# A change to a kernel

A Trainium2 kernel in Tile. Each change is traced through the code before it is run; then its result is given, and at the end why.

## The inputs

From the reference program:

~~~python
D_MODEL = 2048
BATCH = 1
SEQ = 128
DEPTH = 1
DEC_BATCH = 1
DEC_SEQ = 256
PAST_LEN = 128
GRID_W = 64
HEAD_DIM = 128
N_HEADS_A = 8
W_A = N_HEADS_A * HEAD_DIM
GROUP_DIM = 128
N_GROUPS_F = 4
W_F = N_GROUPS_F * GROUP_DIM
N_GROUPS_C = 4
W_C = N_GROUPS_C * GROUP_DIM
CHUNK = 128
MAX_WIN_R = 8
WIN_C = 16
QBLK = 128
D_FF = 4 * D_MODEL
N_MOD = 6
IN_WIDTH = 3 * W_A + W_F + 2 * W_C + 3 * D_MODEL
RMS_EPS = 1e-6
kernel_name = "hybrid_natten_fnet_gmlp_diffusion_step"
_first_inputs = setup_inputs
_narrow_inputs = setup_inputs
~~~

The reference program's inputs, by name, type and shape:

~~~text
x_prompt: float32 [1, 128, 2048]
x_sample: float32 [1, 256, 2048]
cache_k: float32 [1, 1, 128, 8, 128]
cache_v: float32 [1, 1, 128, 8, 128]
c: float32 [1, 2048]
c_ctx: float32 [2048]
w_ada: float32 [1, 2048, 12288]
b_ada: float32 [1, 12288]
g_pre_mix: float32 [1, 2048]
g_post_mix: float32 [1, 2048]
g_pre_mlp: float32 [1, 2048]
g_post_mlp: float32 [1, 2048]
w_in: float32 [1, 2048, 10752]
rpb: float32 [1, 8, 15, 31]
g_sgu: float32 [1, 4, 128]
w_spatial: float32 [1, 4, 128, 128]
b_spatial: float32 [1, 4, 128]
w_br_a: float32 [1, 1024, 2048]
w_br_f: float32 [1, 512, 2048]
w_br_c: float32 [1, 512, 2048]
w_out: float32 [1, 2048, 2048]
w_mlp1: float32 [1, 2048, 8192]
w_mlp2: float32 [1, 8192, 2048]
~~~

## The kernel

This version passes the check below. Parts that the changes do not touch are left out, as marked.

~~~python
import math
from collections import deque
from contextlib import ExitStack
import numpy as np
import concourse.bass as bass
import concourse.tile as tile
from concourse import mybir
from concourse._compat import with_exitstack
from concourse.masks import make_identity
F32 = mybir.dt.float32
F32R = mybir.dt.float32r
AF = mybir.ActivationFunctionType
ALU = mybir.AluOpType
AX = mybir.AxisListType
P = 128
D = 2048
KT = D // P
TOK = 384
NT = 3
SEG = ((0, 0, 128), (1, 128, 384))
EPS = 1e-6
# ... lines 22 to 25 left out
OFF_Q, OFF_K, OFF_V, OFF_F, OFF_U, OFF_VG = 0, 1024, 2048, 3072, 3584, 4096
OFF_G = (4608, 4608 + 2048, 4608 + 4096)
@with_exitstack
def hybrid_layer_kernel(ctx: ExitStack, tc: tile.TileContext, I: dict, O: dict):
    nc = tc.nc
    PS = bass.MemoryType.PSUM
    cst = ctx.enter_context(tc.tile_pool(name="cst", bufs=1))
    area = ctx.enter_context(tc.tile_pool(name="area", bufs=1))
    wp = ctx.enter_context(tc.tile_pool(name="wp", bufs=3))
    tp = ctx.enter_context(tc.tile_pool(name="tp", bufs=2))
    pacc = ctx.enter_context(tc.tile_pool(name="pacc", bufs=6, space=PS))
    pmis = ctx.enter_context(tc.tile_pool(name="pmis", bufs=2, space=PS))
    dram = ctx.enter_context(tc.tile_pool(name="dram", bufs=1, space=bass.MemoryType.DRAM))
# ... lines 39 to 41 left out
    w_out = I["w_out"][0]
# ... lines 43 to 46 left out
    def acc_tile(name):
        return pacc.tile([P, 512], F32, tag="acc", name=name)
    def mis_tile(name):
        return pmis.tile([P, 512], F32, tag="mis", name=name)
    def tt(eng, out, a, b, op):
        eng.tensor_tensor(out=out, in0=a, in1=b, op=op)
    def f32(ap):
        return ap.bitcast(F32)
    def split(full, hi, lo):
        nc.scalar.copy(out=hi, in_=full)
        tt(nc.vector, lo, full, f32(hi), ALU.subtract)
    R_BUFS = 4
    H_BUFS = 4
    RED_AFTER = 4
    ADD_AFTER = 9
    N_EARLY = 6
    stream = []
    state = {"done": 0, "dma": 0}
    halves = deque()
    raws = {}
    late = deque()
    urgent = deque()
    side = deque()
    delayed = []
# ... lines 71 to 73 left out
    def emit_dma(i):
        _, w, k0, nk, c0, nc_ = stream[i][:6]
        if i < early["n"]:
            raw = early_raw[i % N_EARLY]
        else:
            raw = wp.tile([P, 1024], F32, tag="raw", name=f"raw{i}", bufs=R_BUFS)
# ... lines 80 to 84 left out
    def advance():
# ... lines 86 to 95 left out
        raw = raws.pop(i)
        if e[0] == "W":
            for hf in range(e[3] * e[5] // 512):
                hi = wp.tile([P, 512], F32R, tag="whi", name=f"whi{i}_{hf}", bufs=H_BUFS)
                lo = wp.tile([P, 512], F32R, tag="wlo", name=f"wlo{i}_{hf}", bufs=H_BUFS)
# ... lines 101 to 104 left out
    def next_half():
        while not halves:
            advance()
        h = halves.popleft()
        while len(halves) < H_BUFS - 2 and state["done"] < len(stream):
            advance()
        return h
    def slot():
        for _ in range(1 if len(late) <= 6 else 2 if len(late) <= 12 else 3):
# ... lines 114 to 124 left out
    def flush():
        while late:
            late.popleft()()
    def WA(w, nkt, c0):
        return [("W", w, k, 4, c0, 256) for k in range(0, nkt, 4)]
    def WB(w, k0, nkt, c0):
        return [("W", w, k, 2, c0, 512) for k in range(k0, k0 + nkt, 2)]
    ident = cst.tile([P, P], F32, name="ident")
    make_identity(nc, ident)
    ones = cst.tile([P, P], F32, name="ones")
    nc.vector.memset(ones, 1.0)
    mhalf = cst.tile([P, 16], F32, name="mhalf")
    nc.vector.memset(mhalf, -0.5)
    bT = cst.tile([P, 6, 16], F32, name="bT")
    cT = cst.tile([P, 32], F32, name="cT")
    vT = cst.tile([P, 52], F32, name="vT")
    silT = cst.tile([P, 2, 16], F32, name="silT")
# ... lines 142 to 149 stand in the diff
    g_pre_mlp = vT[:, 32:48]
    g_sgu = vT[:, 48:52]
    def bc2(v16):
        return v16.unsqueeze(1).to_broadcast([P, 2, v16.shape[1]])
    def rsqrt_mean(out, ssq, n, count):
        nc.vector.tensor_scalar(out=out, in0=ssq, scalar1=1.0 / count, scalar2=EPS,
                                op0=ALU.mult, op1=ALU.add)
        nc.gpsimd.tensor_tensor(out=out, in0=out, in1=mhalf[:, :n], op=ALU.pow)
    def rsqrt_add(out, ssq, part, n, count):
        nc.vector.scalar_tensor_tensor(out=out, in0=ssq, scalar=1.0 / count, in1=part, op0=ALU.mult, op1=ALU.add)
        nc.gpsimd.tensor_tensor(out=out, in0=out, in1=mhalf[:, :n], op=ALU.pow)
    def diag(dst, r):
        tt(nc.vector, dst, ident.unsqueeze(1).to_broadcast([P, NT, P]), r.unsqueeze(2).to_broadcast([P, NT, P]), ALU.mult)
    def nop():
        pass
    hA = area.tile([P, 2, 16, TOK], F32R, tag="A", name="hA")
    bx = area.tile([P, 16 * 386], F32, tag="B1", name="bx")
    er = [area.tile([P, 8 * 386], F32, tag=f"B2{c}", name=f"er{c}") for c in "ab"]
    S1 = area.tile([P, 4, 1536], F32, tag="S1", name="S1a")
    xT = area.tile([P, 16, TOK], F32, tag="S2", name="xT")
# ... lines 170 to 176 stand in the diff
    vb = tp.tile([P, P], F32, tag="sq", name="vbias")
    nc.sync.dma_start(out=vc[0:16, :], in_=row16(I["c_ctx"]))
    nc.scalar.dma_start(out=vc[16:32, :], in_=row16(I["c"][0]))
    nc.sync.dma_start(out=x_nat[:, 0, :], in_=I["x_prompt"][0])
    for t in range(2):
        nc.sync.dma_start(out=x_nat[:, 1 + t, :], in_=I["x_sample"][0, t * P:(t + 1) * P])
    nc.scalar.dma_start(out=vg_[0:16, :], in_=row16(I["g_pre_mix"][0]))
    nc.scalar.dma_start(out=vg_[16:32, :], in_=row16(I["g_post_mix"][0]))
    nc.scalar.dma_start(out=vg_[32:48, :], in_=row16(I["g_pre_mlp"][0]))
    nc.scalar.dma_start(out=vg_[48:52, :], in_=I["g_sgu"][0])
    nc.scalar.dma_start(out=vb[0:96, :], in_=row16(I["b_ada"][0]))
    pv = mis_tile("pv")
    nc.tensor.transpose(pv[:, 0:32], vc[0:32, :], ident[0:32, 0:32])
    nc.vector.tensor_copy(out=cT, in_=pv[:, 0:32])
    nc.scalar.activation(out=silT.rearrange("p v k -> p (v k)"), in_=cT, func=AF.Sigmoid)
    tt(nc.vector, silT.rearrange("p v k -> p (v k)"), silT.rearrange("p v k -> p (v k)"), cT, ALU.mult)
    mods = {}
    CHUNKS = [(1, 0, 4), (1, 4, 4), (1, 8, 4), (1, 12, 4), (0, 0, 4), (0, 4, 4), (0, 8, 4), (0, 12, 4)]
    def new_mod(i):
        if i < len(CHUNKS):
            mods[i] = mis_tile(f"sc{i}")
            nc.vector.memset(mods[i], 0.0)
    new_mod(0)
    def ada_pe(i, kk0):
        m, c0, nk = CHUNKS[i]
        wd = nk * P
        nr = 8 // nk
        def run(raw):
            ps = mods[i]
            for q in range(nr):
                k = kk0 + q
                r = raw[:, q * wd:(q + 1) * wd]
                g = 32 * (k % 4)
                nc.tensor.matmul(ps[g:g + 2, :wd], silT[:, :, k], r, start=k < 4, stop=k >= KT - 4)
            if kk0 + nr == KT:
                mod_ready(i)
# ... lines 213 to 222 stand in the diff
                elif m == 5:
                    if "t" not in a2bc:
                        a2bc["t"] = area.tile([P, 2, D], F32, tag="a2", name="a2")
                    accs[m, j] = [a2bc["t"][:, v, 512 * j:512 * (j + 1)] for v in range(2)]
                else:
                    if "t" not in evacuated:
                        evacuated["t"] = area.tile([P, 2, 2, 512], F32, tag="B2a", name="corr")
                    accs[m, j] = [evacuated["t"][:, int(m == "f"), v, :] for v in range(2)]
            acc = accs[m, j]
            for q in range(2):
                k = kk0 + q
                r = raw[:, q * 512:(q + 1) * 512]
                for v in range(2):
                    if k == 0:
                        nc.vector.tensor_scalar(out=acc[v], in0=r, scalar1=vec[:, v, 0:1],
                                                scalar2=None, op0=ALU.mult)
# ... lines 239 to 244 left out
    def row_sums(two):
        pb = mis_tile("sum")
# ... lines 247 to 249 left out
        row = tp.tile([P, 256], F32, tag="row", name="rowsum", bufs=1)
        nc.scalar.copy(out=row, in_=pb[:, 0:256])
        return row
    def row_out(row, name):
        dr = dram.tile([4, 256], F32, name=name)
        nc.gpsimd.dma_start(out=dr, in_=row.rearrange("(g r) n -> g r n", r=32)[:, 0, :])
        return dr.rearrange("(v h) n -> v (h n)", v=2)
    def row_in(dst, dr):
        for v in range(2):
            nc.gpsimd.dma_start(out=dst[v], in_=dr[v:v + 1, :].to_broadcast([P, 512]))
    def plus1_times(dst, m, g, s):
        nc.vector.scalar_tensor_tensor(out=dst[:, :, s], in0=modT[:, m, :, s], scalar=1.0,
                                       in1=bc2(g[:, s]), op0=ALU.add, op1=ALU.mult)
    def mod_done(m, j):
        s = slice(4 * j, 4 * j + 4)
        def red():
            last["row"] = row_sums(accs.pop((m, j)))
        def tr():
            pr = mis_tile(f"red{m}{j}")
            row = last.pop("row")
            for n in range(2):
                nc.tensor.transpose(pr[:, n * P:(n + 1) * P], row[:, n * P:(n + 1) * P], ident)
            last["red"] = pr
        def fin():
            dst = modT[:, m, :, s]
# ... lines 275 to 284 stand in the diff
        def load():
            for q, src in enumerate((I["b_ada"][0:1, 5 * D + 512 * j:5 * D + 512 * (j + 1)],
                                     I["g_post_mlp"][0:1, c])):
                a2bc[j, q] = tp.tile([P, 512], F32, tag="sq", name=f"bg{j}{q}")
                nc.gpsimd.dma_start(out=a2bc[j, q], in_=src.to_broadcast([P, 512]))
        two = [a2bc["t"][:, v, c] for v in range(2)]
        def red():
            accs.pop((5, j))
            a2bc["row"] = row_out(row_sums(two), f"gt2row{j}")
        def back():
            row_in(two, a2bc.pop("row"))
        def fin():
            for q, op in enumerate((ALU.add, ALU.mult)):
                tt(nc.vector, a2bc["t"][:, :, c], a2bc["t"][:, :, c],
                   a2bc[j, q].unsqueeze(1).to_broadcast([P, 2, 512]), op)
        return [load, red, back] + [nop] * 10 + [fin]
    def ADA(m, j):
        fin = (lambda: gt2_done(j)) if m == 5 else mod_done(m, j)
        return [("D", w_ada, k, 2, m * D + 512 * j, 512, ada_dve(m, j, k, fin, silT)) for k in range(0, KT, 2)]
    def corr_done(name):
        h = {}
        def red():
# ... lines 307 to 310 left out
        def add():
            dst, after = evacuated[name]
# ... lines 313 to 320 left out
    def CORR(name, c0):
        fin = corr_done(name)
        return [("D", w_in, k, 2, c0, 512, ada_dve(name, 0, k, fin, modT[:, 0])) for k in range(0, KT, 2)]
    NJ = 3
    last = {}
# ... lines 326 to 329 left out
    for _, k0, nk in CHUNKS[:CHUNKS.index((0, 0, 4))]:
# ... lines 331 to 334 left out
    for k in range(0, KT, 4):
        for p, c in enumerate(T_COLS):
            e_w.append(("W", w_in, k, 4, c, 256))
            work.extend([("t", p, k), ("t", p, k + 2)])
    SCHED = "ssssssssWH sssWCsssWCssWCh " + "WChshssWCsssWCssWCh " * 3 + "WChshsssWCssssWCh " * 3 + "WCHWCWCC"
    stream.extend((e_ada if ch == "s" else e_w).popleft() for ch in SCHED if ch in "sW")
    assert not e_ada and not e_w
    early["n"] = len(stream)
    main = WA(w_in, KT, OFF_K + 256)
    for c in (0, 256):
        main += WA(w_in, KT, OFF_Q + 512 + c)
    for c in (0, 256):
        main += WA(w_in, KT, OFF_K + 512 + c)
    main += WB(w_in, 0, KT, OFF_V + 512)
    main += WB(w_in, 0, KT, OFF_VG)
    for c in (0, 256):
        main += WA(w_in, KT, OFF_U + c)
    for p in range(8):
        for gi in range(3):
# ... lines 354 to 366 stand in the diff
    for i, e in enumerate(main):
        stream.append(e)
        if i in CORR_AT:
# ... lines 370 to 376 stand in the diff
        def run(raw):
            for q in range(2):
                tag, b0, nb = (("B1", 0, 6), ("B2a", 6, 3), ("B2b", 9, 3))[(k0 + q >= 6) + (k0 + q >= 9)]
                if tag not in last:
                    last[tag] = area.tile([P, 2, nb, 512], F32R, tag=tag, name=f"wz{tag}")
                k = k0 + q - b0
                last["w", k0 + q] = (last[tag][:, 0, k, :], last[tag][:, 1, k, :])
                split(raw[:, q * 512:(q + 1) * 512], *last["w", k0 + q])
        return ("D", w2, 48 + k0, 2, 1536, 512, run)
    mlp = []
    for qd in range(4):
        if qd == 0:
            for k in range(0, KT, 2):
                for p in range(NJ):
                    mlp.append(("W", w1, k, 2, 256 * p, 256))
# ... lines 392 to 404 left out
    dl = []
# ... lines 406 to 414 left out
        def run():
            pt = acc_tile(f"pxt{k}")
            for t in range(NT):
                nc.tensor.transpose(pt[:, t * P:(t + 1) * P], x_nat[:, t, k * P:(k + 1) * P], ident)
            if k % 2:
                nc.scalar.copy(out=xT[:, k, :], in_=pt[:, :TOK])
            else:
                nc.vector.tensor_copy(out=xT[:, k, :], in_=pt[:, :TOK])
        return run
    def sq_x(t):
        def run():
            nc.scalar.activation(out=S1.rearrange("p a n -> p (a n)")[:, t * D:(t + 1) * D], in_=x_nat[:, t, :],
                                 func=AF.Square, accum_out=st[:, t:t + 1])
# ... lines 428 to 433 left out
    def rs_bc2():
        pr0 = acc_tile("pr0")
        nc.tensor.matmul(pr0[:, :TOK], ones, last["dg0"].rearrange("p t n -> p (t n)"), start=True, stop=True)
        last["rbc"] = tp.tile([P, TOK], F32, tag="tb", name="rbc", bufs=1)
# ... lines 438 to 445 left out
    xtask.extend(sq_x(t) for t in range(NT))
    xtask.extend(do_xT(k) for k in range(5))
    xtask.append(rs_bc)
    xtask.extend(do_xT(k) for k in range(5, 10))
    xtask.append(rs_bc2)
    xtask.extend(do_xT(k) for k in range(10, KT))
    def mod_ready(i):
        m, c0, nk = CHUNKS[i]
        row = tp.tile([P, 512], F32, tag="sq", name=f"row{i}")
        nc.scalar.copy(out=row[:, :nk * P], in_=mods.pop(i)[:, :nk * P])
        new_mod(i + 1)
        def fin():
            pr = mis_tile(f"fin{i}")
# ... lines 459 to 477 left out
        for v, lo, hi in SEG:
# ... lines 479 to 484 left out
        nc.scalar.copy(out=hA[:, 0, k, :], in_=htmp[k])
# ... lines 486 to 488 left out
    def make_h(k, nk, shift):
        def a():
# ... lines 491 to 493 left out
            if nk == 2:
# ... lines 495 to 497 left out
        def b():
            h_lo(k + 1, shift)
            h_hi(k + 3, shift)
            h_lo(k + 2, shift)
            h_lo(k + 3, shift)
        return [a, b] if nk == 4 else [a]
    def of(x):
        return lambda p, k: x[:, p, k, :]
    src_h = of(hA)
    def mm3(out, wh, wl, xh, xl, start, stop):
# ... lines 508 to 527 stand in the diff
        xl = src(1, k)[:, t * P:(t + 1) * P]
        nc.tensor.matmul(ps[t], xh, hi, start=first, stop=False)
        nc.tensor.matmul(ps[t], xh, lo, start=False, stop=False)
        nc.tensor.matmul(ps[t], xl, hi, start=False, stop=last_)
# ... lines 532 to 542 stand in the diff
        ps = [acc_tile(f"{name}_{t}") for t in range(NT)]
        for k in range(nkt):
            h = next_half()
            mmB(ps, h, k_off + k, src, k == 0, k == nkt - 1)
            slot()
        late.extend(evac(ps))
    def tokv(u):
        return u.rearrange("p (t n) -> p t n", t=NT)
    def featv(u):
        return u.rearrange("p (n t) -> p n t", t=TOK)
    def evac_tok(dst, after=None):
        def one(ps, t):
            def run():
                nc.scalar.copy(out=dst[:, t, :], in_=ps[t])
                if after is not None and t == NT - 1:
                    after()
            return run
        return lambda ps: [one(ps, t) for t in range(NT)]
    def evac_feat(dst, n0, scale=None):
        def one(ps, n):
            def run():
                if scale is None:
                    nc.vector.tensor_copy(out=dst[:, n0 + n, :], in_=ps[n][:, :TOK])
                else:
                    nc.scalar.activation(out=dst[:, n0 + n, :], in_=ps[n][:, :TOK], func=AF.Copy, scale=scale)
# ... lines 568 to 578 left out
        ps = early_ps[kind, b]
        for kk in range(k, k + (1 if kind == "w" else 2)):
# ... lines 581 to 590 left out
    for ch in SCHED:
        if ch in "sW":
            advance()
            for _ in range(3):
                if xtask:
                    xtask.popleft()()
        elif ch in "Cc":
            consume()
            if ch == "C":
                consume()
        elif ch == "h" and todo:
            todo.popleft()()
        elif ch == "H":
# ... lines 604 to 618 stand in the diff
    S2 = area.tile([P, 4, 1536], F32, tag="S2", name="S2a")
    oA = area.tile([P, 2, 8, TOK], F32R, tag="B1", name="oA")
    oF = {}
    at2 = area.tile([P, 8 * 386], F32, tag="B2b", name="att2")
    v_u = (v0_u, tokv(S2[:, 0]))
    q_u = (q0_u, featv(S2[:, 1]))
    k_u = (k0_u, featv(S2[:, 2]))
    vg_u = tokv(S2[:, 3])
    u_u = featv(S1[:, 0])
    new_k = O["new_k"][0, 0].rearrange("s h d -> s (h d)")
# ... lines 629 to 633 left out
        def run():
            v_ready[g] = True
            nc.gpsimd.dma_start(out=new_v[:, 512 * g:512 * (g + 1)], in_=v_u[g][:, 0, :])
# ... lines 637 to 658 left out
    def do_ck(g):
        def run():
            pc = mis_tile(f"pck{g}")
            for h in range(4):
                nc.tensor.transpose(pc[:, h * P:(h + 1) * P], ckn[:, (4 * g + h) * P:(4 * g + h + 1) * P], ident)
            nc.vector.tensor_copy(out=ckT[:, 4 * g:4 * g + 4, :].rearrange("p h s -> p (h s)"), in_=pc)
# ... lines 665 to 678 left out
        def run():
            a()
            b()
        return run
    def put_o(po, dst, k):
        nc.scalar.copy(out=dst[:, 0, k, 0:TOK], in_=po)
# ... lines 685 to 707 left out
        def run():
            po = mis_tile(f"f3{g}")
            nc.tensor.matmul(po[:, 0:FC], dftc[:, 0, :], ft[:, 0:FC], start=True, stop=True)
            nc.tensor.matmul(po[:, FC:TOK], dftc[:, 1, :], ft[:, FC:TOK], start=True, stop=True)
            heads["f", g] = po
        return run
    def four4(g):
        def run():
            po = heads.pop(("f", g))
            nc.scalar.copy(out=ft[:, FC:TOK], in_=po[:, FC:TOK])
            for t0, n, c0, s0 in ((0, P, 0, FC), (P, 2 * P, 65, FC + 63)):
                h = n // 2
                cc, ss = po[:, c0 + 1:c0 + h], ft[:, s0:s0 + h - 1]
                nc.scalar.copy(out=fo[:, t0:t0 + h + 1:h], in_=po[:, c0:c0 + h + 1:h])
                tt(nc.vector, fo[:, t0 + 1:t0 + h], cc, ss, ALU.add)
                tt(nc.vector, fo[:, t0 + n - 1:t0 + h:-1], cc, ss, ALU.subtract)
            put_o(fo, oF["t"], g)
# ... lines 725 to 742 left out
    def att_max(h):
        def run():
            p0, p1 = heads.pop(h)
            s0 = tp.tile([P, 512], F32, tag="sq", name=f"s0_{h}")
            s1 = tp.tile([P, TOK], F32, tag="ta", name=f"s1_{h}", bufs=1)
# ... lines 748 to 759 left out
    def att_exp(h):
        def run():
            _, _, parts, n = soft[h]
            for i, s in enumerate(parts):
                nc.scalar.activation(out=s, in_=s, func=AF.Exp, bias=n[:, i:i + 1], accum_out=n[:, 4 + i:5 + i])
        return run
    def att_norm(h):
        def run():
            _, _, parts, n = soft[h]
            nc.vector.reciprocal(out=n[:, 8:11], in_=n[:, 4:7])
            for i, s in enumerate(parts):
                nc.vector.tensor_scalar(out=s, in0=s, scalar1=n[:, 8 + i:9 + i], scalar2=None, op0=ALU.mult)
        return run
    def att_t(h):
        def run():
            s0, s1, _, _ = soft.pop(h)
            pa = mis_tile(f"pa{h}")
            pb = mis_tile(f"pb{h}")
            for kt in range(4):
                nc.tensor.transpose(pa[:, kt * P:(kt + 1) * P], s0[:, kt * P:(kt + 1) * P], ident)
            for kt in range(3):
                c1 = (kt + 1) % 3 * P
                nc.tensor.transpose(pb[:, kt * P:(kt + 1) * P], s1[:, c1:c1 + P], ident)
            heads[h] = (pa, pb)
        return run
    def att_p(h):
        def run():
            pa, pb = heads.pop(h)
            nc.vector.tensor_copy(out=pt[:, :, 0:P], in_=pa.rearrange("p (k q) -> p k q", k=4))
            nc.scalar.copy(out=pt[:, 0:3, P:256], in_=pb[:, :TOK].rearrange("p (k q) -> p k q", k=3))
# ... lines 790 to 792 left out
        def run():
            assert v_ready[g]
            po = mis_tile(f"po{h}")
            c = slice(hh * P, (hh + 1) * P)
            nc.tensor.matmul(po[:, 0:P], v_u[g][:, 0, c], pt[:, 3, 0:P], start=True, stop=True)
            nc.tensor.matmul(po[:, P:TOK], v_u[g][:, 1, c], pt[:, 0, :], start=True, stop=False)
            nc.tensor.matmul(po[:, P:TOK], v_u[g][:, 2, c], pt[:, 1, :], start=False, stop=False)
            nc.tensor.matmul(po[:, P:TOK], cv[:, h * P:(h + 1) * P], pt[:, 2, :], start=False, stop=True)
            heads[h] = po
# ... lines 802 to 805 left out
        def run():
            pk = mis_tile(f"pk{g}")
            for hh in range(4):
                nc.tensor.transpose(pk[:, hh * P:(hh + 1) * P], k_u[g][:, hh, 0:P], ident)
            kn = tp.tile([P, 512], F32, tag="sq", name=f"kn{g}")
            nc.scalar.copy(out=kn, in_=pk)
            nc.gpsimd.dma_start(out=new_k[:, 512 * g:512 * (g + 1)], in_=kn)
# ... lines 813 to 834 left out
    def v_ssq(t):
        def run():
            nc.scalar.activation(out=gct, in_=vg_u[:, t, :], func=AF.Square)
            nc.vector.tensor_reduce(out=st[:, 4 * t:4 * t + 4], in_=gct.rearrange("p (g d) -> p g d", g=4),
                                    axis=AX.X, op=ALU.add)
# ... lines 840 to 843 left out
        def run():
            v3 = vg_u[:, t, :].rearrange("p (g d) -> p g d", g=4)
            tt(nc.vector, v3, v3, st[:, 12 + 4 * t:16 + 4 * t].unsqueeze(2).to_broadcast([P, 4, P]), ALU.mult)
        return run
    def gate1(g):
        def run():
            pg = mis_tile(f"pg{g}")
            for t in range(NT):
                nc.tensor.matmul(pg[:, t * P:(t + 1) * P], vg_u[:, t, g * P:(g + 1) * P], wsT[:, g, :],
                                 start=True, stop=True)
            heads["g", g] = pg
# ... lines 855 to 905 left out
    src_m = lambda p, k: mt[p][:, k, :]
    src_o = lambda p, k: oA[:, p, k, :] if k < 8 else oF["t"][:, p, k - 8, :] if k < 12 else gt["o"][:, p, k - 12, :]
    sigs = {}
    SIG = (("ta", 1), ("tb", 1)), (("z", 2), ("z", 2)), (("sq", 2), ("sq", 2))
    def sig_evac(gi):
        def one(ps, n):
            def run():
                tag, bufs = SIG[gi][n]
                s = tp.tile([P, TOK], F32, tag=tag, name=f"sig{gi}{n}", bufs=bufs)
                nc.scalar.activation(out=s, in_=ps[n][:, :TOK], func=AF.Sigmoid)
                sigs[gi, n] = s
            return run
        return lambda ps: [one(ps, n) for n in range(2)]
    def br_evac(p, gi):
        def mul(ps, n):
            def run():
                s = sigs[gi, n]
                tt(nc.vector, s, ps[n][:, :TOK], s, ALU.mult)
                if gi:
                    tt(nc.vector, sigs[0, n], sigs[0, n], s, ALU.add)
            return run
        def hi(n):
            return lambda: nc.scalar.copy(out=mt[0][:, 2 * p + n, :], in_=sigs[0, n])
        def lo(n):
            return lambda: tt(nc.vector, mt[1][:, 2 * p + n, :], sigs[0, n], f32(mt[0][:, 2 * p + n, :]), ALU.subtract)
        def tasks(ps):
            t = [mul(ps, n) for n in range(2)]
            if gi == 2:
                t += [nop, hi(0), both(lo(0), hi(1)), lo(1)]
            return t
        return tasks
    u_ready.append(True)
    for p in range(8):
        for gi in range(3):
            blockA(f"g{gi}_{p}", src_h, KT, sig_evac(gi))
        for gi, (nk, off) in enumerate(((8, 0), (4, 8), (4, 12))):
            assert "att1" in progress
            if p == 0 and gi == 2:
                while side:
                    side.popleft()()
# ... lines 946 to 1073 stand in the diff
            def run():
                dst = accn[:, t, c]
                if qd == 0:
                    nc.scalar.copy(out=dst, in_=ps[t])
                else:
                    tt(nc.vector, dst, ps[t], dst, ALU.add)
                if qd == 3:
                    nc.scalar.activation(out=ps[t], in_=dst, func=AF.Square, accum_out=ssq3[:, t, n:n + 1])
                    if n < 3:
                        tt(nc.vector, dst, dst, a2bc["t"][:, min(t, 1), c], ALU.mult)
# ... lines 1084 to 1127 stand in the diff
    for k in range(2 * NZ, KT):
        last["w", k] = next_half()
    for t in range(NT):
        for k in range(KT):
            mmB1(ps3, last["w", k], k, src_f, t, k == 0, k == KT - 1)
        if t == 0:
            flush()
    outs = (O["y_prompt"][0], O["y_sample"][0, 0:P], O["y_sample"][0, P:2 * P])
    for t in range(NT):
        nc.vector.tensor_reduce(out=st[:, 12 + t:13 + t], in_=ssq3[:, t, 0:3], axis=AX.X, op=ALU.add)
        nc.vector.tensor_scalar(out=st[:, 8 + t:9 + t], in0=st[:, 12 + t:13 + t], scalar1=1.0 / D, scalar2=EPS,
                                op0=ALU.mult, op1=ALU.add)
    for t in range(NT):
        w2_evac(3, 3)(ps3)[t]()
        y3 = tp.tile([P, 512], F32, tag="sq", name=f"y3_{t}")
        tt(nc.vector, y3, accn[:, t, 1536:2048], a2bc["t"][:, min(t, 1), 1536:2048], ALU.mult)
# ... lines 1144 to 1152 stand in the diff
        "g_pre_mlp", "g_post_mlp", "w_in", "rpb", "g_sgu", "w_spatial", "b_spatial", "w_br_a", "w_br_f", "w_br_c",
        "w_out", "w_mlp1", "w_mlp2"]
_OUTS = [("y_prompt", (1, 128, 2048)), ("y_sample", (1, 256, 2048)),
         ("new_k", (1, 1, 128, 8, 128)), ("new_v", (1, 1, 128, 8, 128))]
def _constants():
    def dft(n):
        i = np.arange(n)
        a = 2.0 * np.pi * ((i[:, None] * i[None, :]) % n) / n
        return np.cos(a) / np.sqrt(n), np.sin(a) / np.sqrt(n)
    cn, sn = dft(256)
# ... lines 1163 to 1172 left out
def kernel(**inputs):
# ... lines 1174 to 1176 left out
    arrays, I, O = {}, {}, {}
    given = {name: np.ascontiguousarray(inputs[name]) for name in _INS}
    given.update(_constants())
    for name, a in given.items():
        arrays[f"in_{name}_dram"] = a
        I[name] = nc.dram_tensor(f"in_{name}_dram", a.shape, mybir.dt.from_np(a.dtype), kind="ExternalInput").ap()
    for name, shape in _OUTS:
        O[name] = nc.dram_tensor(f"out_{name}_dram", shape, F32, kind="ExternalOutput").ap()
# ... lines 1185 to 1189 left out
~~~

## The check

Each version is built for the chip and then run in the instruction-level simulator with its race detector on. The run must end, and the outputs must be finite and agree with the reference within bounds. A version can fail by a data race, a semaphore race, a deadlock, NaN or inf, wrong values, a read of memory that it has not written, or a refusal by the build. The simulator fills memory that was never written with NaN and refuses most reads of bytes that still belong to an earlier tile. Tile gives a tile its slot at its first write; tiles of one tag take their slots in the order in which the code first writes them, while other ready work may be reordered; a deadlock over slots is found when the kernel is built.

## Change 1, to the kernel above

~~~diff
--- before.py
+++ after.py
@@ -142,8 +142,10 @@
     modT = cst.tile([P, 6, 2, 16], F32, name="modT")
     A1 = cst.tile([P, 2, 16], F32, name="A1")
     A2 = cst.tile([P, 2, 16], F32, name="A2")
-    a1 = cst.tile([P, 2, 16], F32, name="a1")
+    a1 = cst.tile([P, 4, 2, 4], F32, name="a1")
     st = cst.tile([P, 32], F32, name="st")
+    ssq1 = cst.tile([P, NT, 5], F32, name="ssq1")
+    ssq2 = cst.tile([P, NT, 4], F32, name="ssq2")
     ssq3 = cst.tile([P, NT, 4], F32, name="ssq3")
     g_pre_mix = vT[:, 0:16]
     g_post_mix = vT[:, 16:32]
@@ -170,7 +172,6 @@
     x_nat = bx[:, 0:NT * D].rearrange("p (t d) -> p t d", t=NT)
     xn = bx[:, 0:NT * D].rearrange("p (k t) -> p k t", t=TOK)
     early_raw = [er[i // 3][:, i % 3 * 1024:(i % 3 + 1) * 1024] for i in range(N_EARLY)]
-    spill = dram.tile([P, 16, TOK], F32, name="spill")
     row16 = lambda v: v.rearrange("(k p) -> k p", p=P)
     vc = tp.tile([P, P], F32, tag="ta", name="vc", bufs=1)
     vg_ = tp.tile([P, P], F32, tag="tb", name="vgains", bufs=1)
@@ -213,10 +214,16 @@
         return ("D", w_ada, kk0, nr, m * D + P * c0, wd, run)
     accs = {}
     adr = {}
+    a1bc = {}
     def ada_dve(m, j, kk0, on_done, vec):
         def run(raw):
             if (m, j) not in accs:
-                if m in (2, 3, 4):
+                if m == 2:
+                    if "t" not in a1bc:
+                        assert not delayed and not urgent
+                        a1bc["t"] = area.tile([P, 2, D], F32, tag="a2", name="a1b")
+                    accs[m, j] = [a1bc["t"][:, v, 512 * j:512 * (j + 1)] for v in range(2)]
+                elif m in (3, 4):
                     if "t" not in adr:
                         adr["t"] = area.tile([P, 2, 2, 512], F32, tag="a2", name="adr")
                     accs[m, j] = [adr["t"][:, j % 2, v, :] for v in range(2)]
@@ -275,10 +282,21 @@
             tt(nc.vector, dst.rearrange("p v (h n) -> p v h n", h=2), last.pop("red")[:, 0:256].rearrange("p (n v h r) -> p v h n r", n=2, v=2, h=2)[:, :, :, :, 0],
                bT[:, m, s].rearrange("p (h n) -> p h n", h=2).unsqueeze(1).to_broadcast([P, 2, 2, 2]), ALU.add)
             if m == 2:
-                tt(nc.vector, a1[:, :, s], dst, bc2(g_post_mix[:, s]), ALU.mult)
+                tt(nc.vector, a1[:, j], dst, bc2(g_post_mix[:, s]), ALU.mult)
             if m == 4:
                 plus1_times(A2, 4, g_pre_mlp, s)
-        return lambda: [red, nop, tr, fin]
+        def back1():
+            pr = mis_tile(f"a1r{j}")
+            nc.tensor.transpose(pr[0:8, 0:P], a1[:, j].rearrange("p v n -> p (v n)"), ident)
+            row = tp.tile([P, 256], F32, tag="row", name=f"a1row{j}", bufs=1)
+            nc.scalar.copy(out=row[0:8, 0:P], in_=pr[0:8, 0:P])
+            dr = dram.tile([8, P], F32, name=f"a1d{j}")
+            nc.gpsimd.dma_start(out=dr, in_=row[0:8, 0:P])
+            last["a1"] = dr.rearrange("(v n) p -> v (n p)", v=2)
+        def back2():
+            row_in([a1bc["t"][:, v, 512 * j:512 * (j + 1)] for v in range(2)], last.pop("a1"))
+            a1bc[j] = True
+        return lambda: [red, nop, tr, fin] + ([nop, back1, back2] if m == 2 else [])
     a2bc = {}
     def gt2_done(j):
         c = slice(512 * j, 512 * (j + 1))
@@ -354,13 +372,32 @@
             main += WA(w_in, KT, OFF_G[gi] + 256 * p)
         for gi, nk in enumerate((8, 4, 4)):
             main += WA(w_br[gi], nk, 256 * p)
-    for p in range(8):
-        main += WA(w_out, KT, 256 * p)
-    DL, DE = 62, 196
+    for n in range(3):
+        main += WB(w_out, 0, KT, 512 * n)
+    main += WA(w_out, KT, 1536)
+    wy = {}
+    def y_entry(k0):
+        def run(raw):
+            for i in range(2):
+                k = k0 + 2 * i
+                tag, b0 = ("B2a", 0) if k < 6 else ("B2b", 6)
+                if tag not in wy:
+                    wy[tag] = area.tile([P, 2, 6, 256], F32R, tag=tag, name=f"wy{tag}")
+                hl = [wy[tag][:, p, k - b0:k - b0 + 2, :].rearrange("p k n -> p (k n)") for p in range(2)]
+                split(raw[:, i * 512:(i + 1) * 512], *hl)
+                for kk in range(2):
+                    wy[k + kk] = [x[:, kk * 256:(kk + 1) * 256] for x in hl]
+        return ("D", w_out, k0, 4, 1792, 256, run)
+    for i in range(3):
+        main.insert(len(main) - 14 + 4 * i, y_entry(4 * i))
+    main.append(("W", w_out, 12, 4, 1792, 256))
+    DL, DE = 62, 188
     CORR_AT = (0, 2, 3, 5, 6, 8, 9, 11, 13, 14, 16, 18, 20, 21, 23, 25)
     corr = deque(CORR("v0", OFF_V) + CORR("f", OFF_F))
     dl = []
-    for m in (2, 4, 3):
+    for m in (4, 3, 2):
+        if m == 2:
+            dl += [None] * 5
         for j in range(4):
             dl += ADA(m, j)
     di = 0
@@ -370,7 +407,8 @@
             stream.append(corr.popleft())
         want = min(max(0, len(dl) * (i + 1 - DL) // (DE - DL)), len(dl))
         while di < want:
-            stream.append(dl[di])
+            if dl[di]:
+                stream.append(dl[di])
             di += 1
     NZ = 6
     def z_entry(k0):
@@ -508,20 +546,20 @@
         nc.tensor.matmul(out, wh, xh, start=start, stop=False)
         nc.tensor.matmul(out, wh, xl, start=False, stop=False)
         nc.tensor.matmul(out, wl, xh, start=False, stop=stop)
-    def mmA(ps, half, k0, src, first, last_, width=TOK, nk=2):
+    def mmA(ps, half, k0, src, first, last_, cols=slice(0, TOK), nk=2):
         hi, lo = half
         h3 = hi.rearrange("p (k n) -> p k n", k=nk)
         l3 = lo.rearrange("p (k n) -> p k n", k=nk)
         for kk in range(nk):
             k = k0 + kk
-            xh = src(0, k)[:, 0:width]
-            xl = src(1, k)[:, 0:width]
+            xh = src(0, k)[:, cols]
+            xl = src(1, k)[:, cols]
             s0 = first and kk == 0
             s1 = last_ and kk == nk - 1
             for n in range(len(ps)):
                 wh = h3[:, kk, n * P:(n + 1) * P]
                 wl = l3[:, kk, n * P:(n + 1) * P]
-                mm3(ps[n][:, :width], wh, wl, xh, xl, s0, s1)
+                mm3(ps[n][:, cols], wh, wl, xh, xl, s0, s1)
     def mmB1(ps, half, k, src, t, first, last_):
         hi, lo = half
         xh = src(0, k)[:, t * P:(t + 1) * P]
@@ -532,11 +570,11 @@
     def mmB(ps, half, k, src, first, last_):
         for t in range(NT):
             mmB1(ps, half, k, src, t, first, last_)
-    def blockA(name, src, nkt, evac, k_off=0, width=TOK):
+    def blockA(name, src, nkt, evac, k_off=0):
         ps = [acc_tile(f"{name}_{n}") for n in range(2)]
         for k in range(0, nkt, 2):
             h = next_half()
-            mmA(ps, h, k_off + k, src, k == 0, k == nkt - 2, width)
+            mmA(ps, h, k_off + k, src, k == 0, k == nkt - 2)
             slot()
         late.extend(evac(ps))
     def blockB(name, src, nkt, evac, k_off=0):
@@ -604,15 +642,11 @@
             while todo:
                 todo.popleft()()
     assert not work and not todo and not xtask
-    def spill_x(k):
-        return lambda: nc.scalar.dma_start(out=spill[:, k:k + 2, :], in_=xT[:, k:k + 2, :])
     at = area.tile([P, 4096], F32, tag="a2", name="att")
     ckn = at[:, 0:1024]
     cv = at[:, 1024:2048]
     def load_cache(dst, name):
         return lambda: nc.scalar.dma_start(out=dst, in_=I[name][0, 0].rearrange("s h d -> s (h d)"))
-    n_spill = KT // 2
-    side.extend(spill_x(2 * i) for i in range(n_spill))
     side.extend([load_cache(ckn, "cache_k"), load_cache(cv, "cache_v")])
     blockA("k01", src_h, KT, evac_feat(k0_u, 2))
     assert len(side) <= 2
@@ -946,128 +980,120 @@
                 mt[0] = area.tile([P, 16, TOK], F32R, tag="S2", name="mH")
                 mt[1] = area.tile([P, 16, TOK], F32R, tag="S1", name="mL")
             blockA(f"b{gi}_{p}", src_o, nk, br_evac(p, gi), k_off=off)
-    yx = area.tile([P, 2, 16, TOK], F32, tag="A", name="yx")
+    yx = area.tile([P, 2, NT, D], F32, tag="A", name="yx")
     ya = yx[:, 0]
     xr = yx[:, 1]
+    xs = (I["x_prompt"][0], I["x_sample"][0, 0:P], I["x_sample"][0, P:2 * P])
+    def load_x(t, c):
+        return lambda: nc.sync.dma_start(out=xr[:, t, c:c + 1024], in_=xs[t][:, c:c + 1024])
+    for t in range(NT):
+        for c in (0, 1024):
+            side.extend([nop] * 5)
+            side.append(load_x(t, c))
+    def y_sq(ps, t, n):
+        return lambda: nc.scalar.activation(out=ps, in_=ps, func=AF.Square, accum_out=ssq1[:, t, n:n + 1])
+    def y_sc(ps, t, c):
+        def run():
+            assert c.start // 512 in a1bc
+            tt(nc.vector, ya[:, t, c], ps, a1bc["t"][:, min(t, 1), c], ALU.mult)
+        return run
+    def y_evac(n, c):
+        w = c.stop - c.start
+        return lambda ps: [f for t in range(NT) for f in (y_sc(ps[t][:, :w], t, c), y_sq(ps[t][:, :w], t, n))]
+    for n in range(3):
+        blockB(f"y{n}", src_m, KT, y_evac(n, slice(512 * n, 512 * (n + 1))))
+    ps = [acc_tile(f"y3_{t}")[:, 0:256] for t in range(NT)]
     for k in range(0, KT, 2):
-        side.extend([nop] * 5)
-        side.append(lambda k=k: nc.sync.dma_start(out=xr[:, k:k + 2, :], in_=spill[:, k:k + 2, :]))
-    ysum = {}
-    def y_sq(p, ps, n):
-        def run():
-            k = 2 * p + n
-            if k == 0:
-                ysum["t"] = tp.tile([P, TOK], F32, tag="ta", name="sqa", bufs=1)
-                nc.scalar.activation(out=ysum["t"], in_=ps[n][:, :TOK], func=AF.Square)
-            else:
-                sq = tp.tile([P, TOK], F32, tag="sq", name=f"ysq{k}")
-                nc.scalar.activation(out=sq, in_=ps[n][:, :TOK], func=AF.Square)
-                if k >= KT - 2:
-                    ysum["pair"].append(sq)
-                else:
-                    tt(nc.vector, ysum["t"], ysum["t"], sq, ALU.add)
-        return run
-    def y_sc(p, ps, n):
-        def run():
-            k = 2 * p + n
-            for v, lo, hi in SEG:
-                nc.vector.tensor_scalar(out=ya[:, k, lo:hi], in0=ps[n][:, lo:hi], scalar1=a1[:, v, k:k + 1],
-                                        scalar2=None, op0=ALU.mult)
-        return run
-    def y_evac(p):
-        return lambda ps: [f(p, ps, n) for f in (y_sq, y_sc) for n in range(2)]
-    for p in range(7):
-        blockA(f"y{p}", src_m, KT, y_evac(p))
-    def colsum(pc, sq, first, last_):
-        for t in range(NT):
-            nc.tensor.matmul(pc[:, t:t + 1], sq[:, t * P:(t + 1) * P], ones[:, 0:1], start=first, stop=last_)
-    def rstd_bc(pb, r):
-        for t in range(NT):
-            nc.tensor.matmul(pb[:, t * P:(t + 1) * P], r[:, t:t + 1].to_broadcast([P, P]), ident, start=True, stop=True)
-    ps7 = [acc_tile(f"y7_{n}") for n in range(2)]
-    for k in range(0, KT - 2, 2):
-        mmA(ps7, next_half(), k, src_m, k == 0, False)
+        h = next_half()
+        for kk in range(2):
+            mmB(ps, [x[:, 256 * kk:256 * (kk + 1)] for x in h], k + kk, src_m, k + kk == 0, k + kk == KT - 1)
         slot()
+    late.extend(y_evac(3, slice(1536, 1792))(ps))
+    for k in (12, 14):
+        h = next_half()
+        for kk in range(2):
+            wy[k + kk] = [x[:, 256 * kk:256 * (kk + 1)] for x in h]
+    ps4 = [acc_tile(f"y4_{t}")[:, 0:256] for t in range(NT)]
+    c4 = slice(1792, 2048)
+    def y4(t, ks, first=False, last_=False):
+        for k in ks:
+            mmB1(ps4, wy[k], k, src_m, t, first and k == ks[0], last_ and k == ks[-1])
+    def y4_fin(t):
+        sq = tp.tile([P, 512], F32, tag="sq", name=f"ysq{t}")
+        nc.scalar.activation(out=sq[:, 0:256], in_=ps4[t], func=AF.Square, accum_out=ssq1[:, t, 4:5])
+        y_sc(ps4[t], t, c4)()
+        rsqrt_add(st[:, t:t + 1], ssq1[:, t, 4:5], st[:, 3 + t:4 + t], 1, D)
+    def x2_f(t):
+        for n in range(4):
+            c = slice(512 * n, 512 * (n + 1))
+            nc.vector.scalar_tensor_tensor(out=ya[:, t, c], in0=ya[:, t, c], scalar=st[:, t:t + 1], in1=xr[:, t, c],
+                                           op0=ALU.mult, op1=ALU.add)
+            nc.scalar.activation(out=xr[:, t, c], in_=ya[:, t, c], func=AF.Square, accum_out=ssq2[:, t, n:n + 1])
+    def r2_f(t):
+        nc.vector.tensor_reduce(out=st[:, 6 + t:7 + t], in_=ssq2[:, t, :], axis=AX.X, op=ALU.add)
+        rsqrt_mean(st[:, 9 + t:10 + t], st[:, 6 + t:7 + t], 1, D)
+    def hn_f(t):
+        for n in range(4):
+            c = slice(512 * n, 512 * (n + 1))
+            nc.scalar.activation(out=xr[:, t, c], in_=ya[:, t, c], func=AF.Copy, scale=st[:, 9 + t:10 + t])
+    hn_t = {}
+    def tr_f(t, g):
+        hn_t[t, g] = mis_tile(f"hn{t}{g}")
+        for i in range(4):
+            c = 512 * g + P * i
+            nc.tensor.transpose(hn_t[t, g][:, i * P:(i + 1) * P], xr[:, t, c:c + P], ident)
+    h2t = {}
+    def src_h2(p, k):
+        return h2t["a"][:, p, k, :] if k < 8 else h2t[k // 4][:, p, k % 4, :]
+    def ev_f(t, g):
+        v = min(t, 1)
+        ph = hn_t.pop((t, g))
+        full = tp.tile([P, 512], F32, tag="sq", name=f"hf{t}{g}")
+        for i in range(4):
+            k = 4 * g + i
+            nc.vector.tensor_scalar(out=full[:, i * P:(i + 1) * P], in0=ph[:, i * P:(i + 1) * P], scalar1=A2[:, v, k:k + 1],
+                                    scalar2=modT[:, 3, v, k:k + 1], op0=ALU.mult, op1=ALU.add)
+        dst = h2t["a"][:, :, 4 * g:4 * g + 4] if g < 2 else h2t[g]
+        hl = [dst[:, p, :, t * P:(t + 1) * P] for p in range(2)]
+        split(full.rearrange("p (k n) -> p k n", k=4), *hl)
+    y4(0, range(KT), True, True)
     flush()
-    hi, lo = (x.rearrange("p (k n) -> p k n", k=2) for x in next_half())
-    pc1 = mis_tile("r1c")
-    ysum["pair"] = []
-    for n in range(2):
-        for kk in range(2):
-            k = KT - 2 + kk
-            mm3(ps7[n][:, :TOK], hi[:, kk, n * P:(n + 1) * P], lo[:, kk, n * P:(n + 1) * P], src_m(0, k), src_m(1, k),
-                False, kk == 1)
-        if n:
-            tt(nc.vector, ysum["t"], ysum["t"], ysum["pair"][0], ALU.add)
-            colsum(pc1[:, 0:NT], ysum["t"], True, True)
-            nc.vector.tensor_scalar(out=st[:, 4:7], in0=pc1[:, 0:NT], scalar1=1.0 / D, scalar2=EPS,
-                                    op0=ALU.mult, op1=ALU.add)
-        y_sq(7, ps7, n)()
-    pc2 = mis_tile("r1d")
-    colsum(pc2[:, 0:NT], ysum["pair"][1], True, True)
-    rsqrt_add(st[:, 0:3], pc2[:, 0:3], st[:, 4:7], 3, D)
-    for n in range(2):
-        y_sc(7, ps7, n)()
-    r1 = mis_tile("r1")
-    rstd_bc(r1, st[:, 0:3])
     while urgent or side:
         (urgent or side).popleft()()
     assert not delayed and state["done"] >= mlp_start
-    h2t = [area.tile([P, 2, 8, 388], F32R, tag="B1", name="h2a"),
-           area.tile([P, 2, 4, 388], F32R, tag="B2a", name="h2b"),
-           area.tile([P, 2, 4, 388], F32R, tag="B2b", name="h2c")]
-    def src_h2(p, k):
-        return h2t[0][:, p, k, :] if k < 8 else h2t[k // 4 - 1][:, p, k % 4, :]
-    sq2 = tp.tile([P, TOK], F32, tag="ta", name="sq2", bufs=1)
-    for hb, b0, nb in ((h2t[0], 0, 8), (h2t[1], 8, 4), (h2t[2], 12, 4)):
-        sh2 = modT[:, 3, :, b0:b0 + nb].rearrange("p v k -> p k v")
-        nc.scalar.copy(out=hb[:, 0, :, TOK:386], in_=sh2)
-        tt(nc.vector, hb[:, 1, :, TOK:386], sh2, f32(hb[:, 0, :, TOK:386]), ALU.subtract)
-    xT2 = area.tile([P, 16, TOK], F32, tag="S1", name="xT2")
-    def x2_a(k):
-        tt(nc.vector, ya[:, k, :], ya[:, k, :], r1[:, :TOK], ALU.mult)
-        tt(nc.vector, xT2[:, k, :], xr[:, k, :], ya[:, k, :], ALU.add)
-    def x2_b(k):
-        for v, lo, hi in SEG:
-            nc.scalar.activation(out=src_h2(0, k)[:, lo:hi], in_=xT2[:, k, lo:hi], func=AF.Copy, scale=A2[:, v, k:k + 1])
-    def x2_c(k):
-        for v, lo, hi in SEG:
-            nc.vector.scalar_tensor_tensor(out=src_h2(1, k)[:, lo:hi], in0=xT2[:, k, lo:hi], scalar=A2[:, v, k:k + 1],
-                                           in1=f32(src_h2(0, k)[:, lo:hi]), op0=ALU.mult, op1=ALU.subtract)
-    def x2_d(k):
-        if k == 0:
-            nc.scalar.activation(out=sq2, in_=xT2[:, k, :], func=AF.Square)
-        else:
-            sq = tp.tile([P, TOK], F32, tag="z", name=f"xsq{k}")
-            nc.scalar.activation(out=sq, in_=xT2[:, k, :], func=AF.Square)
-            tt(nc.vector, sq2, sq2, sq, ALU.add)
+    for t in range(NT):
+        nc.vector.tensor_reduce(out=st[:, 3 + t:4 + t], in_=ssq1[:, t, 0:4], axis=AX.X, op=ALU.add)
+        nc.vector.tensor_scalar(out=st[:, 3 + t:4 + t], in0=st[:, 3 + t:4 + t], scalar1=1.0 / D, scalar2=EPS,
+                                op0=ALU.mult, op1=ALU.add)
+    y4_fin(0)
+    x2_f(0)
+    y4(1, range(KT), True, True)
+    r2_f(0)
+    hn_f(0)
+    y4_fin(1)
+    x2_f(1)
+    k2 = (12, 13, 14, 15) + tuple(range(12))
+    y4(2, k2[:9], True, False)
+    tr_f(0, 0)
+    y4(2, k2[9:], False, True)
+    h2t["a"] = area.tile([P, 2, 8, TOK], F32R, tag="B1", name="h2a")
+    h2t[2] = area.tile([P, 2, 4, TOK], F32R, tag="B2a", name="h2b")
+    h2t[3] = area.tile([P, 2, 4, TOK], F32R, tag="B2b", name="h2c")
+    x2 = area.tile([P, NT, D], F32, tag="S1", name="x2")
     accn = area.tile([P, NT, D], F32, tag="S2", name="accn")
     def ff_evac(p):
         def fin(ps):
-            z, sb = {}, {}
+            z = {}
             def t1(n):
                 z[n] = tp.tile([P, TOK], F32, tag="z", name=f"z{p}{n}")
-                sb[n] = tp.tile([P, 2], F32, tag="sb", name=f"sb{p}{n}")
-                tt(nc.vector, z[n], ps[n][:, :TOK], r2, ALU.mult)
-                nc.scalar.copy(out=sb[n], in_=ps[n][:, TOK:386])
-            def t2(n):
-                for v, lo, hi in SEG:
-                    nc.scalar.activation(out=z[n][:, lo:hi], in_=z[n][:, lo:hi], func=AF.Relu, bias=sb[n][:, v:v + 1])
+                nc.scalar.activation(out=z[n], in_=ps[n][:, :TOK], func=AF.Relu)
             def t3(n):
                 nc.scalar.activation(out=ff[:, 0, 2 * p + n, :], in_=z[n], func=AF.Square)
                 tt(nc.vector, z[n], z[n], z[n], ALU.mult)
             def t4(n):
                 tt(nc.vector, ff[:, 1, 2 * p + n, :], z[n], f32(ff[:, 0, 2 * p + n, :]), ALU.subtract)
-            return [lambda f=f, n=n: f(n) for f in (t1, t2, t3, t4) for n in range(2)]
+            return [lambda f=f, n=n: f(n) for f in (t1, t3, t4) for n in range(2)]
         return fin
-    x2v = xT2.rearrange("p k (t n) -> p k t n", t=NT)
-    def do_x2(k):
-        def run():
-            pt_ = mis_tile(f"px2{k}")
-            for t in range(NT):
-                nc.tensor.transpose(pt_[:, t * P:(t + 1) * P], xT2[:, k, t * P:(t + 1) * P], ident)
-            nc.scalar.copy(out=xT2[:, k, :], in_=pt_[:, :TOK])
-        return run
     def w2_evac(qd, n):
         c = slice(512 * n, 512 * (n + 1))
         def one(ps, t):
@@ -1084,44 +1110,55 @@
             return run
         return lambda ps: [one(ps, t) for t in range(NT)]
     ps0 = [[acc_tile(f"m0{p}_{n}") for n in range(2)] for p in range(NJ)]
-    def x2_run(**ks):
-        for f, k in ks.items():
-            if k < KT:
-                dict(a=x2_a, b=x2_b, c=x2_c)[f](k)
-    x2_run(a=0)
-    x2_run(a=1, b=0)
-    x2_run(b=1, c=0)
-    x2_run(a=2, b=2, c=1)
-    for k in range(0, KT, 2):
+    first = [(0, 0), (0, 1), (0, 2), (2, 0)]
+    held = [next_half() for _ in first]
+    def m0(t):
+        for (k, p), h in zip(first, held):
+            mmA(ps0[p], h, k, src_h2, k == 0, False, slice(t * P, (t + 1) * P))
+    ev_f(0, 0)
+    y4_fin(2)
+    x2_f(2)
+    r2_f(1)
+    hn_f(1)
+    m0(0)
+    tr_f(1, 0)
+    ev_f(1, 0)
+    tr_f(0, 1)
+    r2_f(2)
+    hn_f(2)
+    ev_f(0, 1)
+    m0(1)
+    tr_f(2, 0)
+    ev_f(2, 0)
+    tr_f(1, 1)
+    ev_f(1, 1)
+    m0(2)
+    tr_f(2, 1)
+    ev_f(2, 1)
+    for t in range(NT):
+        nc.gpsimd.dma_start(out=x2[:, t, :], in_=ya[:, t, :])
+    fill = deque((t, g) for g in (2, 3) for t in range(NT))
+    for k in range(2, KT, 2):
         for p in range(NJ):
-            mmA(ps0[p], next_half(), k, src_h2, k == 0, k == KT - 2, 386)
-            if k == 0:
-                x2_run(**(dict(a=3, c=2), dict(a=4, b=3), dict(a=5, b=4, c=3))[p])
-            elif p < 2:
-                x2_run(a=k + 4 + p, b=k + 3 + p, c=k + 2 + p)
-            if p == 2:
-                for kd in range(0 if k == 0 else k + 2, min(k + 4, KT)):
-                    x2_d(kd)
-            if k == KT - 2 and p < 2:
-                r2s = mis_tile(f"r2{p}")
-                if p == 0:
-                    colsum(r2s, sq2, True, True)
-                    rsqrt_mean(st[:, 0:3], r2s[:, 0:3], 3, D)
-                else:
-                    rstd_bc(r2s, st[:, 0:3])
+            if (k, p) in first:
+                continue
+            if fill and hn_t:
+                ev_f(*next(iter(hn_t)))
+            mmA(ps0[p], next_half(), k, src_h2, False, k == KT - 2)
+            if fill:
+                tr_f(*fill.popleft())
+                if not fill:
+                    ev_f(*next(iter(hn_t)))
     ff = area.tile([P, 2, 16, TOK], F32R, tag="A", name="ff")
     src_f = of(ff)
-    r2 = tp.tile([P, TOK], F32, tag="tb", name="r2", bufs=1)
-    nc.vector.tensor_copy(out=r2, in_=r2s[:, :TOK])
     for p in range(NJ):
         late.extend(ff_evac(p)(ps0[p]))
     late.popleft()()
     late.popleft()()
-    side.extend(do_x2(k) for k in range(KT))
     for qd in range(4):
         for p in range(8):
             if qd or p >= NJ:
-                blockA(f"m{qd}{p}", src_h2, KT, ff_evac(p), width=386)
+                blockA(f"m{qd}{p}", src_h2, KT, ff_evac(p))
         for n in range(4 if qd < 3 else 3):
             blockB(f"z{qd}{n}", src_f, KT, w2_evac(qd, n))
     ps3 = [acc_tile(f"zl{t}") for t in range(NT)]
@@ -1144,9 +1181,9 @@
         rsqrt_add(st[:, 12 + t:13 + t], ssq3[:, t, 3:4], st[:, 8 + t:9 + t], 1, D)
         for n in range(4):
             c = slice(512 * n, 512 * (n + 1))
-            o = accn[:, t, c].rearrange("p (k n) -> p k n", n=P)
-            i0 = o if n < 3 else y3.rearrange("p (k n) -> p k n", n=P)
-            nc.vector.scalar_tensor_tensor(out=o, in0=i0, scalar=st[:, 12 + t:13 + t], in1=x2v[:, 4 * n:4 * n + 4, t, :],
+            o = accn[:, t, c]
+            i0 = o if n < 3 else y3
+            nc.vector.scalar_tensor_tensor(out=o, in0=i0, scalar=st[:, 12 + t:13 + t], in1=x2[:, t, c],
                                            op0=ALU.mult, op1=ALU.add)
             (nc.sync if n % 2 == 0 else nc.scalar).dma_start(out=outs[t][:, c], in_=accn[:, t, c])
 _INS = ["x_prompt", "x_sample", "cache_k", "cache_v", "c", "c_ctx", "w_ada", "b_ada", "g_pre_mix", "g_post_mix",
~~~

### Trace

1. The diff in order.
- `a1` becomes [P,4,2,4]; `ssq1` [P,NT,5] and `ssq2` are new; `spill` goes.
- `a1bc`: the m == 2 sums use a [P,2,D] tile under tag "a2"; `back1`/`back2` send `a1` through DRAM and broadcast it.
- `main`: three WB blocks for w_out, one WA for columns 1536:1792, three `y_entry` D entries (tags B2a, B2b) and one last W entry; DE is 188, and the m order is 4, 3, 2 with five `None`.
- `mmA` takes a column slice; `blockA` loses `width`.
- Spilling gives way to `load_x` from the inputs into `xr`.
- The y phase is token-major: `ssq1`, `ps4`, `y4`, `x2_f`, `hn_f`, `tr_f`, `ev_f`; `h2t` and `x2` sit on B1, B2a, B2b, S1.
- The first MLP block uses `held` and `m0(t)`, then a full-width loop; the r2 and shift columns go. The output reads `x2`.

2. Does the gate reach the broadcast tile in the right layout? `fin` writes `a1[:, j]`, [P,2,4]. `back1` transposes [P,8] into `pr[0:8, 0:P]`, copies it to `row[0:8, 0:P]` and then to `dr` [8,P]. The view "(v n) p -> v (n p)" gives 2 rows of 512, which `row_in` spreads to `a1bc["t"][:, v, 512*j:...]`. The same columns are read by `y_sc`, with `min(t, 1)` selecting context or sample. The layout agrees. The queue lines that time `delayed` and `urgent` are left out; `y_sc` asserts that `c.start // 512 in a1bc`.

3. Are the w_out entries placed and indexed correctly? With L entries before insertion, the inserts land before original entries L-14, L-10 and L-6. The last WB occupies L-12 to L-5, so all run after the last `src_o` block in program order apart from short lookahead. `y_entry(0)` fills B2a slots 0 to 3, `y_entry(4)` fills B2a 4,5 and B2b 0,1, `y_entry(8)` fills B2b 2 to 5. Each tile is 2*6*256*4 = 12288 bytes, below the 8*386*4 = 12352 of that tag. Weights k = 12 to 15 stay in two halves. Every `wy[k]` has a writer before `y4` reads it.

4. Does holding halves form a slot cycle? At the pop of the second w_out half, the queue keeps two, so four slots are occupied: k12, k14, a, b. `held` pops a, b, c, d. After popping c, the queue is [d] and `while len(halves) < H_BUFS - 2` advances to e, the fifth after a; e needs the slot of a, and a is read by `m0` later. The blocked write of e does not hold back other ready work: `ev_f`, `y4_fin(2)` and `m0` need tags sq, mis, acc and B1, none of them queued behind e. After `m0(2)`, a is released and e is written. No cycle follows.

5. Accumulators: y3 has three "acc" tiles and `ps4` three, making six. `ps0` is first written in `m0(0)`, after `y4_fin(2)` has read the last `ps4` tile. `y4(2, k2[:9], True, False)` starts at k = 12, and `k2[9:]` stops at k = 11; each t has its own bank. The accumulation there is sound.

6. Row statistics: `ssq1[:, t, 0:4]` has writers from `y_sq` for n = 0 to 3; slot 4 is written in `y4_fin` before `rsqrt_add`. `ssq2` has four writes per t in `x2_f` before `r2_f`. `hn_f` overwrites `xr` after those squares. DMA, GpSimd and engine dependencies are on plain tiles. Nothing unwritten is read.

7. Are all h2 groups present? `ev_f(t,0)` precedes `m0(t)`, whose k runs over 0 to 3. Group 1 is complete before the loop reaches k = 4. The fills (2,0) to (3,2), in group and t order, occur at k = 2 p = 1,2, k = 4 p = 0,1,2 and k = 6 p = 0, before k = 8. Sizes: h2a is 2*8*384*4 = 24576, below the 24704 of B1. The data is present.

8. The column-sliced start flags. `m0(t)` calls `mmA(ps0[p], h, k, src_h2, k == 0, False, slice(t * P, (t + 1) * P))`. In `mmA`, `s0 = first and kk == 0` reaches `mm3(ps[n][:, cols], ..., s0, s1)`, which gives the first product `start=start`. `ps0[p][n]` is one [P,512] F32 tile, 2048 bytes, one bank, and all three t slices lie in it.

9. What does each start clear? By the Trainium skill's PSUM page, a matmul with first_mm clears the written bits over the whole 2 KiB bank in the quadrants that it writes, leaving data alone; a later matmul without it overwrites where the bit is clear. Run by hand for `ps0[0][0]`:
- m0(0): k = 0, start on columns 0:128; k = 0,1,2,3 accumulate. Bits set on 0:128.
- m0(1): k = 0, start on 128:256 clears the bank, so 0:128 lose their bits with data kept. Bits end set on 128:256.
- m0(2): start on 256:384 clears again. Bits end set only on 256:384.

10. Does a later matmul rely on the lost bits? The loop skips (2,0) for p = 0 and reaches k = 4: `mmA(ps0[p], next_half(), k, src_h2, False, k == KT - 2)`, full columns 0:384, start False. Its first product overwrites 0:256 and adds on 256:384. For tokens 0 to 255, hidden features of p = 0 lose k = 0 to 3, four of sixteen input tiles. For p = 1 and 2, the loop resumes at k = 2, so k = 0 and 1 are lost. A middle trip (k = 8) adds normally, and k = 14 ends the sum.

11. Could anything restore it? Between `m0(2)` and the loop, only `tr_f`, `ev_f` and three DMAs run; transposes go to "mis" banks. No add-back exists. Any order of the three starts leaves two slices without bits. The quadrants are the same for all slices (128 partitions), so no quadrant separation helps.

12. Effect: `ff_evac` applies Relu and Square to the six affected feature tiles of quarter 0, and w2 mixes them into every output column of both token outputs. The values stay finite: overwritten sums are ordinary partial sums. Six of 64 hidden tiles are materially wrong for two thirds of the tokens, followed by an RMS-normalised MLP branch.

13. Weighing: the slot pressure of step 4 resolves and the layouts of steps 2, 3 and 7 hold. The bank-wide clear of step 9 is certain on every schedule and raises no error on the chip. The forecast is a finished run with finite outputs that miss the reference.

Verdict before the run: it gives wrong values (chance of passing: 12 in 100).

### Result

The version deadlocked.

~~~text
DeadlockException: Deadlock detected!
Tile whi412_0_10188 (needed by I-10190, InstTensorCopy from kernel.py::56) is waiting for a slot of tag 'whi' of pool 'wp' (bufs=4); all of that tag's slots are held by whi408_0_9956, whi409_0_9962, whi410_0_10176, whi411_0_10182.
Tile raw416_10192 (needed by I-10193, InstDMACopy from kernel.py::80) is waiting for a slot of tag 'raw' of pool 'wp' (bufs=4); all of that tag's slots are held by raw412_9960, raw413_10174, raw414_10180, raw415_10186.
If the tiles on a line above must be live at the same time, raise bufs= for their tag or give some of them another tag.
  line 1222, in kernel: with tile.TileContext(nc) as tc:
~~~

## Trying a fix

whi412_0 waits for one of four 'whi' slots, held by whi408_0 to whi411_0: the halves in `held`. raw416 only follows, since raw412 is freed only after the copy that waits and the subtract behind it. `held = [next_half() for _ in first]` also refills: popping 410 and 411 runs `advance` for 412 and 413. So the ScalarE copy I-10190 is issued before `m0`, whose last use of 408 frees its slot. `m0` needs the ScalarE copies in `hn_f` and `ev_f`, likely queued behind the blocked copy; step 4 took them to pass it. The repair can delay 412 until after `m0`; stopping the refill adds no slots. Separately, step 9's fault is certain once the build passes: `m0` passes `k == 0` for every t, though one bank needs one start.

~~~diff
--- before.py
+++ after.py
@@ -1112,8 +1112,8 @@
     ps0 = [[acc_tile(f"m0{p}_{n}") for n in range(2)] for p in range(NJ)]
     first = [(0, 0), (0, 1), (0, 2), (2, 0)]
-    held = [next_half() for _ in first]
+    held = [next_half(), next_half(), halves.popleft(), halves.popleft()]
     def m0(t):
         for (k, p), h in zip(first, held):
-            mmA(ps0[p], h, k, src_h2, k == 0, False, slice(t * P, (t + 1) * P))
+            mmA(ps0[p], h, k, src_h2, k == 0 and t == 0, False, slice(t * P, (t + 1) * P))
     ev_f(0, 0)
     y4_fin(2)
~~~

Two pops refill with 410 and 411, whose slots come from halves that `y4` has read; the next two take them from the queue, so 412 is written only after `m0(2)`. The single start clears each bank once, and later slices overwrite clear columns, then accumulate. The risk is another slot wait in the loop that follows. It looks small. Chance of passing: 77 in 100.

The patched version passed the check.

The pass confirms that the two hunks together are enough: the build completes and the outputs agree, though the patched version was not run on a chip. It does not test either hunk alone, nor the likely ScalarE link. The patch cures both faults. It gives up converting entries 412 and 413 and loading `raw415` and `raw416` ahead of `m0`. Raising `H_BUFS` would not help: `next_half` refills to `H_BUFS - 2`, so four popped halves and that queue make `H_BUFS + 2` tiles. More `bufs` would have to come with the refill count left at two, and six slots would then hold them all, if the space allows.

## Why change 1 failed

The message and the code together give the rule: a tile's first write must not stand ahead of the reads that free its slot when those reads may need work behind it. Before the change each half was read before the next pop, except the last four, `last["w", k]`, where the end of the stream stops the refill; so four slots sufficed. Each bank of the first MLP block had one full-width start. The separate rule is that no matmul with a start may enter a bank and quadrant while another column group there still has products to add.

On a chip. The build stops while the instructions are being ordered, so no program exists and nothing reaches a chip.

The trace in hindsight. Step 4 went wrong. It counted correctly up to "advances to e" and "e needs the slot of a", then closed with "The blocked write of e does not hold back other ready work". That assumed, unchecked, that permitted reordering would always carry `y4_fin(2)`, `ev_f` and `m0` past the blocked copy.

The printed code showed the broken pattern: ordinary use pops one half, refills the queue to two, or to three where an entry yields two halves, and reads the popped one before the next call, so at most four tiles, as many as there are slots, await readers not yet written. Here a fifth tile is written first. Step 4 also calls e "the fifth after a"; it is the fourth after a, the fifth counting it. It left out that the fourth pop asks for a sixth half.

Steps 8 to 12 describe a second fault, sound by the Trainium skill's PSUM page. It was never run alone, since the build stops first, and the patched version does not have it: only t = 0 starts. Step 13 repeats the error of step 4 in saying that the slot pressure resolves, and so forecasts a finished run.

To carry over. When a change collects several buffers through a helper that also prefetches, count the tiles written up to the last read of the oldest one, which frees its slot, and compare with `bufs`; do not count on permitted reordering to close an excess.
